# One transformer layer with attention, mLSTM and squared-ReLU feed-forward branches

A Trainium2 kernel in Tile, and a series of changes to it. Each change is traced through the code, then its result is given.

The kernel is written by Python generator threads that a small build-time scheduler, `Flow`, steps one at a time; each asks for a turn on an engine, for slots of a pool, or for events. An event is set when an instruction has been written or a slot has been granted, so events and turns fix only the order in which instructions are written, and the framework derives the semaphores from that order. The sequence of 2048 tokens is taken in four blocks of 512, and the large products use operands split into a high and a low part, three matmuls for each product. Weights stream through `wraw` and `wsplit`, activations through `rpool`, `ctx`, `temp` and `sc`, and eight PSUM banks are shared through `banks`. At the end `final` sums squares over the features by matmuls against `ones`, transposes the result on the tensor engine and scales it by token on its way out.

## The inputs

The reference program's inputs, by name, type and shape:

~~~text
x: float32 [1, 2048, 1024]
mix_norm_g: float32 [1, 1024]
w_in: float32 [1, 1024, 5640]
conv_w: float32 [1, 4, 1024]
conv_b: float32 [1, 1024]
b_igate: float32 [1, 4]
b_fgate: float32 [1, 4]
rel_bias: float32 [1, 8, 513]
mh_norm_g: float32 [1, 512]
w_att_proj: float32 [1, 512, 1024]
w_mlstm_proj: float32 [1, 512, 1024]
w_out: float32 [1, 1024, 1024]
ffn_norm_g: float32 [1, 1024]
w_up: float32 [1, 1024, 4096]
w_down: float32 [1, 4096, 1024]
final_norm_g: float32 [1024]
~~~

## The kernel

This version passes the check below. Parts that the changes do not touch are left out, as marked.

~~~python
import concourse.bass as bass
import concourse.tile as tile
from concourse import mybir
F32 = mybir.dt.float32
F32R = mybir.dt.float32r
BF16 = mybir.dt.bfloat16
AF = mybir.ActivationFunctionType
ALU = mybir.AluOpType
P = 128
D = 1024
S = 2048
T = 512
NB = S // T
NT = T // P
KT = D // P
AH, AD = 8, 64
MH = 4
FF = 4096
EPS = 1e-6
NEG = -1e30
C0 = 0.25 / 128.0 ** 0.5
C1 = 0.5 / 128.0 ** 0.5
NS = NB // 2
N_W = 44
N_G, N_O, N_F = 2, 2, 8
N_EARLY = 4
N_Q = N_G + N_O + 2 * N_F
PLACES = ("x", "y", "z", "x", "z", "x", "x")
class Event:
    def __init__(self):
        self.at = None
class Pool:
    def __init__(self, items):
        self.free = [((0.0, "sp"), n, i) for n, i in enumerate(items)]
        self.n = len(items)
class Banks(Pool):
    def __init__(self, items):
        super().__init__(items)
        self.want = 2
        self.held = 0
class Thread:
    def __init__(self, gen, prio, n, at):
        self.gen, self.prio, self.n, self.at = gen, prio, n, at
        self.req = None
class Flow:
    SLACK = 800.0
    LAT = dict(pe=dict(act=190.0, dve=190.0, pool=190.0),
               act=dict(pe=220.0, act=130.0, dve=130.0, pool=180.0),
               dve=dict(pe=220.0, act=130.0, dve=130.0, pool=155.0), pool=dict(pe=290.0, act=130.0, dve=60.0),
               sp=dict())
    def __init__(self):
        self.now = (0.0, "sp")
        self.clock = dict(pe=0.0, act=0.0, dve=0.0, pool=0.0, sp=0.0)
        self.ready, self.blocked = [], []
        self.count = 0
    def spawn(self, gen, prio=2):
        th = Thread(gen, prio, self.count, self.now)
        self.count += 1
        self._step(th, None)
    def set(self, ev):
        ev.at = self.now
    def put(self, pool, *items):
        for i in items:
            pool.free.append((self.now, pool.n, i))
            pool.n += 1
    def put_dense(self, pool, *items):
        self.put(pool, *items)
        pool.held -= len(items)
    def _grant(self, th):
        kind, r = th.req[0], th.req
        if kind == "wait":
            if any(e.at is None for e in r[1]):
                return False, None
            th.at = max([th.at] + [e.at for e in r[1]])
            return True, None
        pool, n = r[1], r[2]
        room = len(pool.free)
        if kind == "dense":
            if room < n or pool.held + n > 4:
                return False, None
            pool.held += n
        elif isinstance(pool, Banks):
# ... lines 83 to 108 left out
    def run(self):
        while self.ready or self.blocked:
# ... lines 111 to 141 left out
            self._step(th, e)
def act_ns(n, ps=False, ap=0):
    return (51 if ps else 93) + 0.834 * n + 93 * ap
def dve_ns(n):
    return 70 + 1.042 * n
def dve2_ns(n):
    return 70 + 0.55 * n
class Layer:
    def __init__(self, tc, pool, psum, io):
        self.tc, self.nc, self.io = tc, tc.nc, io
        self.fl = Flow()
        self.make_tiles(pool, psum)
    def make_tiles(self, pool, psum):
        nc = self.nc
        f32 = lambda name, *shape: pool.tile([P, *shape], F32, name=name)
        f32r = lambda name, *shape: pool.tile([P, *shape], F32R, name=name)
        self.wsplit = Pool([f32r(f"wsp{i}", 2, 1024) for i in range(3)])
        self.wraw = Pool([f32(f"wraw{i}", 1024) for i in range(4)])
        self.rpool = Pool([f32r(f"r{i}", 2, T) for i in range(28)])
        self.bias = Pool([f32(f"bias{i}", 640) for i in range(2)])
        self.sc = Pool([(f32(f"sc{i}", 640), f32(f"scs{i}", 4)) for i in range(4)])
        self.temp = Pool([f32(f"tmp{i}", 516) for i in range(6)])
        self.ctx = Pool([f32(f"ctx{i}", 516) for i in range(16)])
        self.banks = Banks([psum.tile([P, 512], F32, name=f"bank{i}") for i in range(8)])
        self.const = f32("const", 2, P)
        self.ident, self.tri = self.const[:, 0], self.const[:, 1]
        self.ones = f32("ones", 2)
        self.identb = pool.tile([P, P], BF16, name="identb")
        self.maskb = pool.tile([P, 1, P], BF16, name="maskb")
        self.gw = f32r("gw", KT, 40)
        self.sel = f32("sel", 8)
        self.bif = f32("bif", NT, 8)
        self.cvw = f32("cvw", 8, 5)
        self.gcol = f32("gcol", 3, KT)
        self.ghead = f32("ghead", MH)
        self.half = f32("half", 4)
# ... lines 178 to 181 left out
        self.cum = [pool.tile([16, 192], F32, name=f"cum{i}") for i in range(2)]
        self.ms = f32("ms", NT + 1, MH)
        self.sm = {n: f32(f"g_{n}", 16) for n in
                   ("lf", "a", "e", "d", "s", "s2", "p", "bc", "bl", "u", "um", "ml", "mt")}
        self.gf = f32("g_gf", NT, 8)
        self.ex = f32("g_ex", 4, 16)
        self.hs = Pool([f32(f"hs{i}", 8, NT) for i in range(2)])
        self.rr = {n: f32(f"r_{n}", NT) for n in ("x", "z0", "z1")}
        self.mid = [f32(f"mid{i}", NT) for i in range(2)]
        self.mid2 = [f32(f"mie{i}", NT) for i in range(2)]
    def setup(self):
        nc, io = self.nc, self.io
        nc.vector.memset(self.half, -0.5)
        nc.vector.memset(self.ones, 1.0)
        yield "sp", 50
        nc.sync.dma_start(self.gcol, io["gcol"].rearrange("p (a b) -> p a b", a=3))
        self.fl.set(self.ev_gain)
        yield "wait", [self.w_sent[2]]
        yield "sp", 700, 2000
        nc.sync.dma_start(self.const, io["consts"].rearrange("p (a b) -> p a b", a=2))
        self.fl.set(self.ev_const)
    def setup_late(self):
        nc, io, fl = self.nc, self.io, self.fl
        yield "wait", [self.x_sent[6], self.ev_const]
        (raw,) = yield "get", self.temp, 1
        gwr = raw[:, :64].rearrange("p (a b) -> p a b", a=KT)
        yield "sp", 60, 2200
        nc.sync.dma_start(raw[:, :64], io["gw"])
        yield "dve", 300
        zero = raw[:, 64:384]
        nc.vector.memset(zero, 0.0)
        nc.vector.tensor_copy(self.gw.rearrange("p a b -> p (a b)"), zero)
        nc.vector.tensor_copy(self.gw[:, :, 0:8], gwr)
        nc.vector.tensor_sub(self.gw[:, :, 32:40], gwr, self.gw[:, :, 0:8].bitcast(F32))
        nc.vector.memset(raw[:, :512], 0.0)
        nc.vector.tensor_copy(self.mtt, raw[:, :512])
        fl.put(self.temp, raw)
        yield "sp", 300, 2200
        nc.sync.dma_start(self.sel, io["sel"])
        nc.sync.dma_start(self.bif[:, 0, 0:4], io["b_i"].to_broadcast([P, 4]))
        nc.sync.dma_start(self.bif[:, 0, 4:8], io["b_f"].to_broadcast([P, 4]))
        nc.sync.dma_start(self.cvw, io["cvw"].rearrange("p (a b) -> p a b", a=8))
        nc.sync.dma_start(self.ghead, io["ghead"])
        yield "dve", 1000
        nc.vector.tensor_copy(self.bif[:, 1:, :], self.bif[:, 0:1, :].to_broadcast([P, NT - 1, 8]))
        nc.vector.tensor_copy(self.identb, self.ident)
        nc.vector.tensor_scalar(self.maskb[:, 0], self.tri, 1.0, -NEG, op0=ALU.subtract, op1=ALU.mult)
        nc.vector.tensor_scalar(self.nsel, self.sel, -1.0, None, op0=ALU.mult)
        nc.vector.tensor_scalar(self.ghead, self.ghead, 0.5, None, op0=ALU.mult)
        nc.vector.memset(self.hist, 0.0)
        nc.vector.memset(self.ms, 0.0)
        for h in range(MH):
            nc.vector.memset(self.cst[h], 0.0)
        for i in range(2):
            nc.vector.memset(self.cum[i], -3e38)
    def loader(self):
        fl, io = self.fl, self.io
        i = 0
        for s in range(NS):
            for n in range(2 * N_W):
                (raw,) = yield "get", self.wraw, 1
                first = s == 0 and n < KT // 2
                if first:
                    yield "wait", [self.x_sent[2 * n]]
                fl.spawn(self.split_w(i, io["w"][n % N_W], raw, self.w_sent[n] if first else None), 0)
                i += 1
            for q in range(N_Q):
                if s == 0 and q >= N_EARLY:
                    raws, evs = [], [Event() for _ in range(4)]
                    fl.spawn(self.quad_w(i, q, raws, evs), 0)
                    for n in range(4):
                        (raw,) = yield "get", self.wraw, 1
                        raws.append(raw)
                        fl.spawn(self.load_w(io["wf"][q, n], raw, evs[n]), 0)
                else:
                    if s == 0:
                        yield "wait", self.td_ev[q]
                    wf, td = io["wf"][q], self.td[q].ap()
                    for n, src in enumerate((wf[0], wf[2], td[0], td[1], wf[3], td[2], td[3])):
                        (raw,) = yield "get", self.wraw, 1
                        fl.spawn(self.split_w(i + n, src, raw), 0)
                i += 7
    def sum_w(self, q):
        fl, V = self.fl, self.nc.vector
        for h in range(2):
            got = yield "get", self.ctx, 4
            a, b, c, d = (x[:, :512] for x in got)
            wf, td = (t[:, :, h * 512:h * 512 + 512] for t in (self.io["wf"][q], self.td[q].ap()))
            kept = [Event() for _ in range(4)]
            for n, x in ((0, a), (1, c), (3, d), (2, b)):
                yield "sp", 900, 2000
                self.nc.sync.dma_start(x, wf[n])
            for n, dst, x, y in ((0, a, c, a), (2, c, d, c), (1, a, d, a), (3, b, b, a)):
                if n == 1:
                    yield "wait", [kept[0]]
                yield "dve", dve_ns(512)
                V.tensor_sub(dst, x, y)
                fl.spawn(self.store(td[n], dst, kept[n]), 1)
            yield "wait", kept
            fl.put(self.ctx, *got)
            fl.set(self.td_ev[q][h])
    def load_w(self, src, raw, ev):
        yield "sp", 1750, 2000
        self.nc.sync.dma_start(raw, src)
        self.fl.set(ev)
    def split_w(self, i, src, raw, sent=None):
        yield "sp", 1750, 2000
        self.nc.sync.dma_start(raw, src)
        if sent is not None:
            self.fl.set(sent)
        yield from self.split_now(i, raw)
        self.fl.put(self.wraw, raw)
    def slot_w(self, i):
        if i > 0:
            yield "wait", [self.wgot[i - 1]]
        (w,) = yield "get", self.wsplit, 1
        self.fl.set(self.wgot[i])
        return w
    def split_now(self, i, raw):
        fl, nc = self.fl, self.nc
        w = yield from self.slot_w(i)
        yield "act", act_ns(1024)
        nc.scalar.copy(w[:, 0], raw)
        yield "dve", dve_ns(1024)
        nc.vector.tensor_sub(w[:, 1], raw, w[:, 0].bitcast(F32))
        self.wtile[i] = w
        fl.set(self.wev[i])
    def quad_w(self, i, q, raws, evs):
        fl, V = self.fl, self.nc.vector
        spilt = [Event() for _ in range(4)]
        def keep(n, raw):
            yield "sp", 1750, 2000
            self.nc.sync.dma_start(self.td[q].ap()[n], raw)
            fl.set(spilt[n])
        yield "wait", [evs[0]]
# ... lines 317 to 335 left out
        V.tensor_sub(b, d, b)
        fl.put(self.wraw, d)
        fl.spawn(keep(2, b), 1)
        yield "wait", [spilt[1]]
        yield "dve", dve_ns(1024)
        V.tensor_sub(a, c, a)
        fl.put(self.wraw, c)
        fl.spawn(keep(3, a), 1)
        yield from self.split_now(i + 5, b)
        yield "wait", [spilt[2]]
        fl.put(self.wraw, b)
        yield from self.split_now(i + 6, a)
        yield "wait", [spilt[3]]
        fl.put(self.wraw, a)
    def next_w(self):
        i = self.wi
        self.wi += 1
        yield "wait", [self.wev[i]]
        return self.wtile[i]
    def mm3(self, ps, lh, ll, rh, rl, first, last):
        mm = self.nc.tensor.matmul
        mm(ps, lh, rh, start=first, stop=False)
        mm(ps, lh, rl, start=False, stop=False)
        mm(ps, ll, rh, start=False, stop=last)
# ... lines 360 to 436 left out
    def dense(self):
        fl = self.fl
        none = [None] * KT
        for b in range(NB):
# ... lines 441 to 447 left out
            yield from self.token_tiles(vs, B["xn"], lambda t, bk: self.evac_v(b, t, bk))
            yield "wait", [self.ev_late]
            (bk,) = yield "get", self.banks, 1
            for k in range(KT):
# ... lines 452 to 471 left out
            if b % 2 == 1:
                G = self.operands()
# ... lines 474 to 489 left out
            O, U = self.operands(), self.operands()
# ... lines 491 to 503 left out
            for i in range(N_F):
                yield from self.quad(*U, self.after_up(s, i), release=i == N_F - 1)
                if i == N_F - 2:
                    D = [self.operands() for _ in range(4)]
# ... lines 508 to 514 left out
    def operands(self):
        return [[None] * 4 for _ in range(7)], [[Event() for _ in range(4)] for _ in range(7)]
    def norm_in(self, b):
        fl, nc = self.fl, self.nc
        B = self.blk[b]
# ... lines 520 to 529 left out
        else:
            (slot,) = yield "get", self.sc, 1
            tot = slot[0]
            for k in range(KT):
                if k > 0:
                    (x,) = yield "get", self.sc, 1
                else:
                    x = slot
                yield "sp", 900, 2000
                nc.sync.dma_start(x[0][:, :T], self.io["xt"][b, k])
                yield "act", act_ns(T)
                nc.scalar.square(x[0][:, :T], x[0][:, :T])
                if k > 0:
                    yield "dve", dve_ns(T)
                    nc.vector.tensor_add(tot[:, :T], tot[:, :T], x[0][:, :T])
                    fl.put(self.sc, x)
                fl.set(ev[k])
        yield "wait", ev
        (bk,) = yield "get", self.banks, 1
        yield "pe", 900
        for t in range(NT):
            nc.tensor.matmul(bk[:, 2 * t:2 * t + 2], tot[:, t * P:(t + 1) * P], self.ones,
                             start=True, stop=True)
        if b == 0:
            fl.put(self.ctx, tot)
        else:
            fl.put(self.sc, slot)
        yield "dve", 75
        nc.vector.tensor_scalar(r, bk[:, :2 * NT].rearrange("p (t a) -> p t a", a=2)[:, :, 0], 1.0 / D, EPS,
# ... lines 559 to 562 left out
        if b == 0:
            fl.set(self.ev_r)
            yield "wait", [self.ev_const]
        if b % 2 == 1:
            yield "wait", [self.blk[b - 1]["xs_free"]]
        elif b > 0:
            yield "wait", [self.taken[b // 2 - 1]]
        (bk,) = yield "get", self.banks, 1
        yield "pe", 1080
        for t in range(NT):
            nc.tensor.matmul(bk[:, t * P:(t + 1) * P], r[:, t:t + 1].to_broadcast([P, P]), self.ident,
                             start=True, stop=True)
        done = [Event() for _ in range(KT)]
        for k in range(KT):
            if b > 0:
                (dst,) = yield "get", self.rpool, 1
                B["xs"].append(dst)
                (x,) = yield "get", self.sc, 1
                xt.append(x)
            fl.spawn(self.scale_in(b, k, xt[k], bk, B["xs"][k], done[k]), 2)
        if b > 0:
            fl.set(B["xs_ev"])
        yield "wait", done
        fl.put(self.banks, bk)
    def square_in(self, b, k, x, tot, ev):
        fl, nc = self.fl, self.nc
        dst, g = self.blk[b]["xg"][k], self.gcol[:, 0, k:k + 1]
        if k > 0:
            yield "wait", [self.w_sent[(k - 1) // 2]]
        yield "sp", 900, 2000
        nc.sync.dma_start(x[:, :T], self.io["xt"][b, k])
        fl.set(self.x_sent[k])
        yield "wait", [self.ev_gain]
        yield "act", act_ns(T, ap=1)
        nc.scalar.mul(dst[:, 0], x[:, :T], g)
        yield "dve", dve_ns(574)
        nc.vector.scalar_tensor_tensor(dst[:, 1], x[:, :T], g, dst[:, 0].bitcast(F32), op0=ALU.mult,
                                       op1=ALU.subtract)
        fl.set(self.blk[b]["xn"][k])
        if k > 0:
            (tmp,) = yield "get", self.temp, 1
        else:
            tmp = tot
        yield "act", act_ns(T)
        nc.scalar.square(tmp[:, :T], x[:, :T])
        if k > 0:
            yield "wait", [ev[k - 1]]
            yield "dve", dve_ns(T)
            nc.vector.tensor_add(tot[:, :T], tot[:, :T], tmp[:, :T])
            fl.put(self.temp, tmp)
        fl.set(ev[k])
    def scale_in(self, b, k, slot, bk, dst, ev):
        fl, nc = self.fl, self.nc
        if b == 0:
            x = slot[:, :T]
        else:
            x = slot[0][:, :T]
            yield "sp", 900, 2000
            nc.sync.dma_start(x, self.io["xt"][b, k])
        yield "dve", dve_ns(574)
        nc.vector.scalar_tensor_tensor(x, x, self.gcol[:, 0, k:k + 1], bk, op0=ALU.mult, op1=ALU.mult)
        fl.set(ev)
        fl.spawn(self.store(self.xnd[b].ap()[k], x, self.xn_kept[b][k]), 2)
        yield from self.split(x, dst)
        fl.set(self.blk[b]["xn" if b > 0 else "xs_done"][k])
        yield "wait", [self.xn_kept[b][k]]
        fl.put(self.ctx if b == 0 else self.sc, slot)
    def split(self, src, dst, scale=1.0):
        yield "act", act_ns(T)
        if scale == 1.0:
            self.nc.scalar.copy(dst[:, 0], src)
        else:
            self.nc.scalar.mul(dst[:, 0], src, scale)
        yield "dve", dve_ns(T)
        if scale == 1.0:
            self.nc.vector.tensor_sub(dst[:, 1], src, dst[:, 0].bitcast(F32))
        else:
            self.nc.vector.scalar_tensor_tensor(dst[:, 1], src, scale, dst[:, 0].bitcast(F32),
                                                op0=ALU.mult, op1=ALU.subtract)
    def attention(self, b):
        fl, B = self.fl, self.blk[b]
        pt = yield "get", self.rpool, 3
        B["pt"] = Pool(pt)
        B["v"] = yield "get", self.rpool, 4
        fl.set(B["v_slots"])
        B["kq"] = {}
        if b == 0:
            yield "wait", [self.ev_late]
        for j in range(4):
            (B["mix"][j],) = yield "get", self.rpool, 1
            if b > 0:
                (vo,) = yield "get", self.rpool, 1
                yield "wait", self.blk[b - 1]["v_spilt"]
                yield "sp", 900, 2000
                src = self.vdram[b - 1].ap().bitcast(F32)[:, :, j * 256:j * 256 + 256]
                self.nc.sync.dma_start(vo.bitcast(F32).rearrange("p a (t c) -> p (a t) c", c=256),
                                       src.rearrange("t p c -> p t c"))
                B["vo"][j] = vo
            for i in range(2):
                h = 2 * j + i
                k, q = yield "get", self.rpool, 2
                B["kq"][h] = (k, q)
                fl.set(B["kq_ev"][h])
# ... lines 666 to 672 left out
    def evac_v(self, b, t, bk):
        fl, nc, B = self.fl, self.nc, self.blk[b]
        yield "wait", [B["v_slots"]]
        v = B["v"][t].rearrange("p a c -> p (a c)").rearrange("p (h a c) -> p h a c", h=AH, a=2)
        src = bk.rearrange("p (h c) -> p h c", h=AH)
        if b == 0:
            r = self.rr["x"][:, t:t + 1]
            yield "wait", [self.ev_r]
            yield "act", act_ns(512, True, 1)
            nc.scalar.mul(v[:, :, 0], src, r)
            yield "dve", dve_ns(574)
            nc.vector.scalar_tensor_tensor(v[:, :, 1], src, r, v[:, :, 0].bitcast(F32), op0=ALU.mult,
# ... lines 685 to 692 left out
        if b + 1 < NB:
            yield "sp", 900, 2000
            nc.sync.dma_start(self.vdram[b].ap().bitcast(F32)[t],
                              B["v"][t].rearrange("p a c -> p (a c)").bitcast(F32))
            fl.set(B["v_spilt"][t])
    def evac_q(self, b, j, bk):
        fl, nc, B = self.fl, self.nc, self.blk[b]
        yield "wait", [B["kq_ev"][2 * j], B["kq_ev"][2 * j + 1]]
        for i in range(2):
# ... lines 702 to 729 left out
    def spill_k(self, b, h, k):
        yield "sp", 900, 2000
        self.nc.sync.dma_start(self.kdram[b].ap().bitcast(F32)[h], k[:, 1].bitcast(F32))
        self.fl.set(self.blk[b]["k_spilt"][h])
    def head(self, b, h):
        fl, nc, B = self.fl, self.nc, self.blk[b]
        k, q = B["kq"][h]
        if b > 0:
            yield "wait", [self.blk[b - 1]["k_spilt"][h]]
            yield "sp", 900, 2000
            nc.sync.dma_start(k[:, 0].bitcast(F32), self.kdram[b - 1].ap().bitcast(F32)[h])
# ... lines 741 to 830 left out
    def scores(self, b, i, k, q, bias, sct, ev):
# ... lines 832 to 862 left out
        fl.set(ev)
    def turn(self, piece, slot, prob, first, ev):
        fl, nc = self.fl, self.nc
        (bk,) = yield "get", self.banks, 1
# ... lines 867 to 880 left out
    def gates(self, b, bk):
        fl, nc, B, sm = self.fl, self.nc, self.blk[b], self.sm
        V = nc.vector
        if b > 0:
            yield "wait", self.blk[b - 1]["mix_ev"][4:]
        (tmp,) = yield "get", self.temp, 1
        yield "act", act_ns(512, True)
# ... lines 888 to 991 left out
    def recurrence(self, b):
        fl, B = self.fl, self.blk[b]
        B["mv"] = yield "get", self.ctx, NT
        fl.set(B["mv_slots"])
        for h in range(MH):
            B["ctx"][h] = yield "get", self.ctx, 6
            fl.set(B["ctx_ev"][h])
            fl.spawn(self.rec_head(b, h), 1)
        yield "wait", B["mix_ev"][4:]
        fl.put(self.ctx, *B["mv"])
# ... lines 1002 to 1015 left out
    def evac_conv_q(self, b, h, bk):
        return self.evac_conv(b, h, 0, bk)
    def evac_conv_k(self, b, h, bk):
        return self.evac_conv(b, h, 1, bk)
    def evac_conv(self, b, h, which, bk):
        fl, nc, B = self.fl, self.nc, self.blk[b]
        yield "wait", [B["ctx_ev"][h]]
        if b > 0:
            yield "wait", [self.blk[b - 1]["qk_ev"][which * MH + h]]
        dst = B["ctx"][h][which][:, :512]
        g = which * MH + h
# ... lines 1027 to 1047 left out
    def evac_og(self, b, h, bk):
        fl, nc, B = self.fl, self.nc, self.blk[b]
        yield "wait", [B["ctx_ev"][h]]
        dst = B["ctx"][h][2][:, :512]
        yield "act", act_ns(512, True)
        nc.scalar.activation(dst, bk, AF.Tanh, scale=0.5)
        fl.put_dense(self.banks, bk)
        yield "pool", 670
        nc.gpsimd.tensor_scalar(dst, dst, 1.0, self.ghead[:, h:h + 1], op0=ALU.add, op1=ALU.mult)
        fl.set(B["og_ev"][h])
# ... lines 1058 to 1145 left out
    def rec_out(self, n, bk, nd, hs, c, ev):
        fl, nc = self.fl, self.nc
        yield "act", act_ns(129, True, 1)
        nc.scalar.mul(nd, bk[:, 260:389], self.ex[:, 1, n:n + 1])
        yield "dve", dve_ns(129)
        nc.vector.tensor_add(nd, bk[:, 0:129], nd)
        fl.put(self.banks, bk)
        (tmp,) = yield "get", self.temp, 1
        yield "act", act_ns(128, False, 1)
        nc.scalar.activation(tmp[:, :P], nd[:, :P], AF.Square, accum_out=hs[:, 2, c:c + 1])
        fl.put(self.temp, tmp)
        fl.set(ev)
    def evac_ga(self, b, j, bk):
        fl, nc, B = self.fl, self.nc, self.blk[b]
        (g,) = yield "get", self.ctx, 1
        yield "act", act_ns(512, True)
        nc.scalar.activation(g[:, :512], bk, AF.Tanh, scale=0.5)
        fl.put_dense(self.banks, bk)
        B["ga"][j] = g
        fl.set(B["ga_ev"][j])
    def evac_att(self, b, j, bk):
        fl, nc, B = self.fl, self.nc, self.blk[b]
        yield "wait", [B["ga_ev"][j]]
        g = B["ga"][j]
        yield "dve", dve_ns(512)
        nc.vector.scalar_tensor_tensor(g[:, :512], g[:, :512], 1.0, bk, op0=ALU.add, op1=ALU.mult)
        fl.put_dense(self.banks, bk)
        fl.spawn(self.store(self.projd.ap()[2 * (b % 2), j], g[:, :512], self.proj_ev[b // 2][0][j, b % 2],
                            self.ctx, g), 1)
    def evac_rec(self, b, j, bk):
        fl = self.fl
        (t,) = yield "get", self.temp, 1
        yield "act", act_ns(512, True)
        self.nc.scalar.copy(t[:, :512], bk)
        fl.put_dense(self.banks, bk)
        kept = self.proj_ev[b // 2][1][j, b % 2]
        fl.spawn(self.store(self.projd.ap()[2 * (b % 2) + 1, j], t[:, :512], kept), 1)
        yield "wait", [kept]
        fl.put(self.temp, t)
# ... lines 1185 to 1206 left out
    def take_split(self, src, m, k, A, aev, scale=1.0):
        (r,) = yield "get", self.rpool, 1
        A[m][k] = r
        yield from self.split(src, r, scale)
        self.fl.set(aev[m][k])
    def combine(self, finish):
# ... lines 1213 to 1215 left out
        def copied(n, name, ps, clear):
            (t,) = yield "get", self.ctx, 1
            held[n][name] = t
            yield "act", act_ns(512, True)
            nc.scalar.copy(t[:, :512], ps)
            fl.set(clear)
            fl.set(ev[n][name])
        def summed(n, name, to, ps, clear):
            yield "wait", [ev[n][name]]
            t = held[n][name]
            yield "dve", dve_ns(512)
            nc.vector.tensor_add(t[:, :512], ps, t[:, :512])
            if clear is None:
                fl.put(self.banks, ps)
            else:
                fl.set(clear)
            yield from finish(n, to, t, None)
        def last(n, ps):
            (t,) = yield "get", self.ctx, 1
            yield from finish(n, "a21", t, ps)
# ... lines 1236 to 1255 left out
        def send(m, x):
            if to is None:
                fl.spawn(self.store(dst[m, k], x, out[m][k]), 1)
            else:
                fl.spawn(self.take_split(x, m, k, *to, scale), 1)
# ... lines 1261 to 1317 left out
    def after_out(self, s, q, U):
        fl, nc = self.fl, self.nc
        V = nc.vector
# ... lines 1321 to 1326 left out
        def load():
            for w in ("a11", "a22", "a12", "a21"):
                for n in range(2):
                    hi, h = where[w]
                    (x,) = yield "get", self.ctx, 1
                    xt[n][w] = x
                    yield "sp", 900, 2000
                    nc.sync.dma_start(x[:, :512], self.io["xt"][2 * s + h, 4 * hi + 2 * q + n])
                    fl.set(ev[n][w])
# ... lines 1336 to 1338 left out
        def add(n, w, done, ps, clear):
            yield "wait", [ev[n][w]]
            if done and w != "a21":
                yield "wait", [first[n][w]]
            t = xt[n][w][:, :512]
            yield "dve", dve_ns(512)
# ... lines 1345 to 1353 left out
        def after(m, n, ps):
            clear = None if m in (1, 4, 6) else Event()
            w, done = (("a11", False), ("a11", True), ("a22", False), ("a12", False), ("a12", True), ("a22", True),
                       ("a21", True))[m]
            fl.spawn(add(n, w, done, ps, clear), 1)
            return clear
        return after
    def x2_tile(self, s, h, j, x, ht, w, hev):
        fl, nc = self.fl, self.nc
        B = self.blk[2 * s + h]
# ... lines 1364 to 1387 left out
    def store(self, dst, src, ev, pool=None, item=None):
        yield "sp", 900, 2000
        self.nc.sync.dma_start(dst, src)
        self.fl.set(ev)
        if pool is not None:
            self.fl.put(pool, item)
# ... lines 1394 to 1411 left out
    def take_u(self, s, D):
        for c in range(4):
            yield from self.take(self.ud.ap()[c], self.u_ev[s][c], 1.0, range(4), *D[c])
        self.fl.set(self.taken[s])
    def take(self, src, evs, scale, ks, A, aev):
        fl = self.fl
        for m in range(7):
            for k in ks:
                yield "wait", [evs[m][k]]
                (x,) = yield "get", self.sc, 1
                loaded = Event()
                fl.spawn(self.store(x[0][:, :512], src[m, k], loaded), 1)
                (r,) = yield "get", self.rpool, 1
                A[m][k] = r
                fl.spawn(self.take1(x, r, scale, loaded, aev[m][k]), 1)
    def take1(self, x, r, scale, loaded, ev):
        yield "wait", [loaded]
        yield from self.split(x[0][:, :512], r, scale)
        self.fl.put(self.sc, x)
        self.fl.set(ev)
# ... lines 1432 to 1438 left out
        def finish(n, which, t, ps):
            t5 = t[:, :512]
            yield "act", act_ns(512)
            nc.scalar.activation(t5, t5 if ps is None else ps, AF.Relu)
            if ps is not None:
                fl.put(self.banks, ps)
            yield "act", act_ns(512)
            nc.scalar.square(t5, t5)
            ut[n][which] = t
            fl.set(uev[n][which])
        return self.combine(finish)
    def residual(self, s):
        fl, nc = self.fl, self.nc
        bks = []
        for h in range(2):
            yield "wait", [self.blk[2 * s + h]["mid"]]
            (bk,) = yield "get", self.banks, 1
            yield "pe", 432
# ... lines 1457 to 1470 left out
    def residual1(self, s, j, h, bk, x, done):
        V = self.nc.vector
# ... lines 1473 to 1481 left out
        V.tensor_add(a, a, x5)
        self.fl.put(self.temp, x)
        self.fl.set(self.res_ev[s][j, h])
    def after_down(self, s, c, q):
        fl, nc = self.fl, self.nc
        acc, ready = self.acc[s], self.acc_ev[s]
        def add(m, n, ps, clear):
            j = 2 * q + n + (4 if m in (2, 3, 4, 5) else 0)
            h = 1 if m in (2, 5, 6) else 0
            if c == 0 and m in (0, 2, 3, 6):
                (acc[j, h],) = yield "get", self.ctx, 1
                a = acc[j, h][:, :512]
# ... lines 1494 to 1496 left out
            else:
# ... lines 1498 to 1500 left out
                nc.vector.tensor_add(a, ps, a)
            if clear is None:
                fl.put(self.banks, ps)
            else:
                fl.set(clear)
            if c == 3 and m in (1, 4, 5, 6):
                fl.set(self.acc_done[s][j, h])
        def after(m, n, ps):
            clear = None if m in (1, 4, 6) else Event()
            fl.spawn(add(m, n, ps, clear), 1)
            return clear
        return after
    def final(self, s):
        fl, nc = self.fl, self.nc
        E = lambda n: [Event() for _ in range(n)]
        tots = yield "get", self.bias, 2
        summed, scaled = [E(8), E(8)], [E(8), E(8)]
        first = [[], []]
        for q in range(2):
            for n in range(2):
                for h, j in ((0, 2 * q + n), (0, 4 + 2 * q + n), (1, 4 + 2 * q + n), (1, 2 * q + n)):
                    fl.spawn(self.final1(s, j, h, tots[h][:, :512], first[h], summed[h], scaled[h]), 2)
        sent = []
        for h in range(2):
            ready = Event()
            fl.spawn(self.final_scale(s, h, tots[h], summed[h], ready), 1)
            for t in range(NT):
                for g in range(2):
                    sent.append(Event())
                    fl.spawn(self.final_out(s, h, t, g, scaled[h][4 * g:4 * g + 4], ready, sent[-1]), 2)
        yield "wait", sent
        fl.put(self.ctx, *self.acc[s].values())
    def final1(self, s, j, h, tot, first, summed, scaled):
        fl, nc = self.fl, self.nc
        yield "wait", [self.acc_done[s][j, h], self.res_ev[s][j, h]]
        a = self.acc[s][j, h][:, :512]
        first.append(summed[j])
        if len(first) == 1:
            yield "act", act_ns(512)
            nc.scalar.square(tot, a)
        else:
            (sq,) = yield "get", self.temp, 1
            yield "act", act_ns(512)
            nc.scalar.square(sq[:, :512], a)
            yield "wait", [first[0]]
            yield "dve", dve_ns(512)
            nc.vector.tensor_add(tot, tot, sq[:, :512])
            fl.put(self.temp, sq)
        fl.set(summed[j])
        yield "act", act_ns(512, False, 1)
        nc.scalar.mul(a, a, self.gcol[:, 2, j:j + 1])
        fl.set(scaled[j])
    def final_scale(self, s, h, slot, summed, ready):
        fl, nc = self.fl, self.nc
        yield "wait", summed[:1]
        (bk,) = yield "get", self.banks, 1
        yield "wait", summed
        yield "pe", 900
        for t in range(NT):
            nc.tensor.matmul(bk[:, 2 * t:2 * t + 2], slot[:, t * P:(t + 1) * P], self.ones,
                             start=True, stop=True)
        fl.put(self.bias, slot)
        r = self.rr[f"z{h}"]
        yield "dve", 75
        nc.vector.scalar_tensor_tensor(r, bk[:, :2 * NT].rearrange("p (t a) -> p t a", a=2)[:, :, 0], 1.0 / D,
                                       self.mid2[h], op0=ALU.mult, op1=ALU.add)
        fl.put(self.banks, bk)
        yield "pool", 960
        nc.gpsimd.tensor_tensor(r, r, self.half, op=ALU.pow)
        fl.set(ready)
    def final_out(self, s, h, t, g, scaled, ready, sent):
        fl, nc = self.fl, self.nc
        yield "wait", scaled
        (bk,) = yield "get", self.banks, 1
        yield "pe", 107 * 4
        for i in range(4):
            nc.tensor.transpose(bk[:, i * P:(i + 1) * P], self.acc[s][4 * g + i, h][:, t * P:(t + 1) * P],
                                self.ident)
        yield "wait", [ready]
        (o,) = yield "get", self.temp, 1
        e = yield "act|dve", 650
        r = self.rr[f"z{h}"][:, t:t + 1]
        if e == "act":
            nc.scalar.mul(o[:, :512], bk, r)
        else:
            nc.vector.tensor_scalar(o[:, :512], bk, r, None, op0=ALU.mult)
        fl.put(self.banks, bk)
        row = (2 * s + h) * T + t * P
        yield "sp", 900, 2000
        nc.sync.dma_start(self.io["out"][row:row + P, g * 512:g * 512 + 512], o[:, :512])
        fl.put(self.temp, o)
        fl.set(sent)
    def late(self):
        yield from self.setup_late()
        self.fl.set(self.ev_late)
    def build(self):
        fl, nc = self.fl, self.nc
        E = lambda n: [Event() for _ in range(n)]
        self.kdram = [nc.dram_tensor(f"kspill{b}", (AH, P, T), F32R, kind="Internal") for b in range(NB - 1)]
        self.vdram = [nc.dram_tensor(f"vspill{b}", (NT, P, D), F32R, kind="Internal") for b in range(NB - 1)]
        f32d = lambda name, *shape: nc.dram_tensor(name, shape, F32, kind="Internal")
        self.td = [f32d(f"wsum{q}", 4, P, 1024) for q in range(N_Q)]
        self.x2d = [f32d(f"x2_{b}", KT, P, T) for b in range(NB)]
        self.xnd = [f32d(f"xn{b}", KT, P, T) for b in range(NB)]
        self.projd = f32d("proj", 4, KT, P, T)
        self.yd, self.hd = f32d("y", 7, 4, P, T), f32d("hn", 7, 4, P, T)
        self.ud = f32d("u", 4, 7, 4, P, T)
        self.wi = 0
        self.wtile = {}
        self.wev = E(NS * (2 * N_W + 7 * N_Q))
        self.td_ev = [E(2) for _ in range(N_EARLY)]
        self.wgot = E(len(self.wev))
        self.xn_kept = [E(KT) for _ in range(NB)]
        self.x_sent, self.w_sent = E(KT), E(KT // 2)
        self.ev_late, self.ev_r, self.ev_gain, self.ev_const = (Event() for _ in range(4))
        self.u_ev = [[[E(4) for _ in range(7)] for _ in range(4)] for _ in range(NS)]
        self.y_ev, self.h_ev = ([[E(4) for _ in range(7)] for _ in range(NS)] for _ in range(2))
        self.taken = E(NS)
        jh = lambda: {(j, h): Event() for j in range(KT) for h in range(2)}
        self.proj_ev = [[jh(), jh()] for _ in range(NS)]
        self.acc = [{} for _ in range(NS)]
        self.acc_ev, self.acc_done, self.res_ev = [jh(), jh()], [jh(), jh()], [jh(), jh()]
        self.blk = []
        for b in range(NB):
            self.blk.append(dict(
                xs=[], xg=[], xs_ev=Event(), xn=E(KT), xs_done=E(KT), x2=E(KT), sums=[], v_slots=Event(), v_ev=E(NT), v_spilt=E(NT),
                kq_ev=E(AH), q_ev=E(AH), k_ev=E(AH), k_spilt=E(AH), kq_all=Event(), head_done=E(AH),
                gates=Event(), mv_slots=Event(), mv_ev=E(NT), ctx={}, ctx_ev=E(MH), qk_ev=E(2 * MH), og_ev=E(MH),
                mix=[None] * 8, mix_ev=E(8), ga={}, ga_ev=E(8), xs_free=Event(), mid=Event(), vo={}, heads_left=[2] * 4))
        fl.spawn(self.setup(), 0)
        fl.spawn(self.norm_in(0), 0)
        fl.spawn(self.loader(), 0)
        fl.spawn(self.late(), 0)
        fl.spawn(self.dense(), 5)
        fl.run()
_X = dict(q=0, k=512, v=1024, mq=1536, mk=2048, mv=2560, mo=3072, i=3584, f=3588, ga=3592, gm=4616)
def _layout(np, p):
    w_in = p["w_in"][0]
    w_att, w_ml, w_out = p["w_att_proj"][0], p["w_mlstm_proj"][0], p["w_out"][0]
    w_up, w_down = p["w_up"][0], p["w_down"][0]
    def feat(w, c):
        return w[:, c:c + P].reshape(-1, P, P).transpose(1, 0, 2).reshape(P, -1)
    def tok(w, kp, c):
        return w[kp * 256:kp * 256 + 256, c:c + 512].reshape(2, P, 512).transpose(1, 0, 2).reshape(P, 1024)
    tiles = [tok(w_in, i, _X["v"]) for i in range(4)]
    tiles += [tok(w_in, i, _X["mv"]) for i in range(4)]
# ... lines 1647 to 1652 left out
    def quad(w, k0, c0):
        w = w.reshape(-1, P, w.shape[1] // P, P)
        return np.stack([w[k:k + 4, :, c:c + 2].transpose(1, 0, 2, 3).reshape(P, 1024)
                         for k in (k0, k0 + 4) for c in (c0, c0 + 4)])
# ... lines 1657 to 1667 left out
    return dict(
        w=np.stack(tiles),
        wf=np.stack(quads),
        x=x,
        xt=x.reshape(NB, T, KT, P).transpose(0, 2, 3, 1),
        gw=w_in[:, _X["i"]:_X["i"] + 8].reshape(KT, P, 8).transpose(1, 0, 2).reshape(P, 64),
        consts=np.concatenate([eye, np.triu(np.ones((P, P), np.float32))], axis=1),
        sel=sel,
        gcol=np.concatenate([cols(p["mix_norm_g"][0]), cols(p["ffn_norm_g"][0]),
                             cols(p["final_norm_g"])], axis=1),
        cvw=conv.reshape(5, 8, P).transpose(2, 1, 0).reshape(P, 40),
# ... lines 1679 to 1682 left out
def kernel(**inputs):
# ... lines 1684 to 1689 left out
    io = {k[3:]: nc.dram_tensor(k, a.shape, mybir.dt.from_np(a.dtype), kind="ExternalInput").ap()
          for k, a in arrays.items()}
    io["out"] = nc.dram_tensor("out_x", (S, D), F32, kind="ExternalOutput").ap()
    with tile.TileContext(nc) as tc:
        with tc.tile_pool(name="sb", bufs=1) as pool, \
                tc.tile_pool(name="ps", bufs=1, space=bass.MemoryType.PSUM) as psum:
# ... lines 1696 to 1699 left out
~~~

## The check

Each version is built for the chip and then run in the instruction-level simulator with its race detector on. The run must end, and the outputs must be finite and agree with the reference within bounds. A version can fail by a data race (a PSUM bank conflict among them), a semaphore race, a deadlock, NaN or inf, wrong values, a read of memory that it has not written, or a refusal by the build. The simulator fills memory that was never written with NaN and refuses most reads of bytes that still belong to an earlier tile. Tile gives a tile its slot at its first write; tiles of one tag take their slots in the order in which the code first writes them, while other ready work may be reordered; a deadlock over slots is found when the kernel is built.

## Change 1, to the kernel above

~~~diff
--- before.py
+++ after.py
@@ -25,6 +25,7 @@
 N_G, N_O, N_F = 2, 2, 8
 N_EARLY = 4
 N_Q = N_G + N_O + 2 * N_F
+LAST = (3, 1)
 PLACES = ("x", "y", "z", "x", "z", "x", "x")
 class Event:
     def __init__(self):
@@ -1534,6 +1535,15 @@
         fl, nc = self.fl, self.nc
         yield "wait", [self.acc_done[s][j, h], self.res_ev[s][j, h]]
         a = self.acc[s][j, h][:, :512]
+        if s == NS - 1 and (j, h) == LAST:
+            (self.sq_last,) = yield "get", self.temp, 1
+            yield "act", act_ns(512)
+            nc.scalar.square(self.sq_last[:, :512], a)
+            fl.set(self.last_ev)
+            yield "act", act_ns(512, False, 1)
+            nc.scalar.mul(a, a, self.gcol[:, 2, j:j + 1])
+            fl.set(scaled[j])
+            return
         first.append(summed[j])
         if len(first) == 1:
             yield "act", act_ns(512)
@@ -1554,12 +1564,19 @@
         fl, nc = self.fl, self.nc
         yield "wait", summed[:1]
         (bk,) = yield "get", self.banks, 1
-        yield "wait", summed
+        last = s == NS - 1 and h == LAST[1]
+        yield "wait", [e for j, e in enumerate(summed) if not last or j != LAST[0]]
         yield "pe", 900
         for t in range(NT):
             nc.tensor.matmul(bk[:, 2 * t:2 * t + 2], slot[:, t * P:(t + 1) * P], self.ones,
-                             start=True, stop=True)
+                             start=t == 0 or not last, stop=not last, skip_group_check=last)
         fl.put(self.bias, slot)
+        if last:
+            yield "wait", [self.last_ev]
+            yield "pe", 900
+            for t in range(NT):
+                nc.tensor.matmul(bk[:, 2 * t:2 * t + 2], self.sq_last[:, t * P:(t + 1) * P], self.ones,
+                                 start=False, stop=True, skip_group_check=True)
         r = self.rr[f"z{h}"]
         yield "dve", 75
         nc.vector.scalar_tensor_tensor(r, bk[:, :2 * NT].rearrange("p (t a) -> p t a", a=2)[:, :, 0], 1.0 / D,
@@ -1577,7 +1594,11 @@
             nc.tensor.transpose(bk[:, i * P:(i + 1) * P], self.acc[s][4 * g + i, h][:, t * P:(t + 1) * P],
                                 self.ident)
         yield "wait", [ready]
-        (o,) = yield "get", self.temp, 1
+        pool = self.temp
+        if s == NS - 1 and h == LAST[1]:
+            pool = (self.sc, self.wraw)[g]
+        (slot,) = yield "get", pool, 1
+        o = slot[0] if pool is self.sc else slot
         e = yield "act|dve", 650
         r = self.rr[f"z{h}"][:, t:t + 1]
         if e == "act":
@@ -1588,7 +1609,7 @@
         row = (2 * s + h) * T + t * P
         yield "sp", 900, 2000
         nc.sync.dma_start(self.io["out"][row:row + P, g * 512:g * 512 + 512], o[:, :512])
-        fl.put(self.temp, o)
+        fl.put(pool, slot)
         fl.set(sent)
     def late(self):
         yield from self.setup_late()
@@ -1612,7 +1633,7 @@
         self.wgot = E(len(self.wev))
         self.xn_kept = [E(KT) for _ in range(NB)]
         self.x_sent, self.w_sent = E(KT), E(KT // 2)
-        self.ev_late, self.ev_r, self.ev_gain, self.ev_const = (Event() for _ in range(4))
+        self.last_ev, self.ev_late, self.ev_r, self.ev_gain, self.ev_const = (Event() for _ in range(5))
         self.u_ev = [[[E(4) for _ in range(7)] for _ in range(4)] for _ in range(NS)]
         self.y_ev, self.h_ev = ([[E(4) for _ in range(7)] for _ in range(NS)] for _ in range(2))
         self.taken = E(NS)
~~~

The change adds the last tile's squares of the final norm to `bk` by a second set of matmuls from `sq_last`, and moves some output tiles to `sc` and `wraw`. Two things are to be checked: whether every column pair of `bk` overwrites in the first set and accumulates in the second, and whether the waits on `last_ev`, `summed` and pool slots can all be met.

With `last` true the first set uses `start=t == 0 or not last`, so only `t = 0` starts. The four outputs `bk[:, 2 * t:2 * t + 2]` cover 128 partitions and the disjoint columns 0-1, 2-3, 4-5 and 6-7. The Trainium skill's PSUM page says that a starting matmul clears the written bits of its whole bank over the quadrants it writes, and that one without start overwrites at a clear bit and adds at a set bit. `final_scale` holds `bk` until its `dve` read is written.

`final1` for tile (3, 1) returns before `first.append(summed[j])`, so no thread waits for `summed[3]` through `first[0]`, and `final_scale` skips index 3. After the two events for which `final1` waited before, `last_ev` needs one `temp` slot and one `act` turn. `sq_last` keeps one of six slots; in `final`, holders of the others wait only for `first[0]`, whose thread holds none, or for engine turns. Outputs of the last `final` with `h` = 1 take `sc` (640 wide) or `wraw` (1024 wide) after `ready`, and return each to its own pool; no printed holder of those slots waits for an event of `final`.

Verdict: it passes the check.

Result: the version passed the check.

## Change 2, to the kernel above

~~~diff
--- before.py
+++ after.py
@@ -196,13 +196,12 @@
         yield "sp", 50
         nc.sync.dma_start(self.gcol, io["gcol"].rearrange("p (a b) -> p a b", a=3))
         self.fl.set(self.ev_gain)
-        yield "wait", [self.w_sent[2]]
-        yield "sp", 700, 2000
+        yield "wait", [self.blk[0]["xn"][3]]
+        yield "sp", 700
         nc.sync.dma_start(self.const, io["consts"].rearrange("p (a b) -> p a b", a=2))
         self.fl.set(self.ev_const)
     def setup_late(self):
         nc, io, fl = self.nc, self.io, self.fl
-        yield "wait", [self.x_sent[6], self.ev_const]
         (raw,) = yield "get", self.temp, 1
         gwr = raw[:, :64].rearrange("p (a b) -> p a b", a=KT)
         yield "sp", 60, 2200
~~~

The change makes the load of `const` wait for `xn[3]` of block 0, and drops the wait of `setup_late` on `x_sent[6]` and `ev_const`. Two things are to be checked: whether the load of `const` is written before `setup_late` reads `ident` and `tri`, and whether `xn[3]` is reached through `ev_gain` and `w_sent` without needing anything that waits for `ev_const`.

`self.ident` and `self.tri` are halves of `const`, which `setup` loads by `nc.sync.dma_start(self.const, ...)`. `setup_late` now asks for one of six `temp` slots, `sp` 60, `dve` 300, `sp` 300 and `dve` 1000, then writes `nc.vector.tensor_copy(self.identb, self.ident)`. No event stands on that path. The load stands behind a series: `x_sent[0]`, `w_sent[0]`, `x_sent[2]`, `w_sent[1]`, then the load of `square_in` 3. These are five `sp` turns one after another, 900 + 1750 + 900 + 1750 + 900 = 6200, then `act` and `dve` turns and 700 more on `sp`.

`setup_late` asks for `sp` from the start, while the loader and every `square_in` with `k > 0` are still held by events. Its copy is written first, so it finds no earlier write of `const` and gets no wait; the later load is ordered behind it.

At the second place the series closes without `ev_const`: `square_in` and `split_w` never wait for it. The fault is the copy, which fills `identb` from bytes of `const` not yet written, on a chip too.

Verdict: it reads memory that it has not written, or goes out of bounds.

Result: the version read memory that it had not written, or went out of bounds.

~~~text
RuntimeError: Attempt to read data for sbuf tensor const_136 (id: 73) accessed memory that's uninitialized
~~~

## Change 3, to the kernel above

This one passes the check and is taken as given; later changes start from it.

~~~diff
--- before.py
+++ after.py
@@ -196,13 +196,12 @@
         yield "sp", 50
         nc.sync.dma_start(self.gcol, io["gcol"].rearrange("p (a b) -> p a b", a=3))
         self.fl.set(self.ev_gain)
-        yield "wait", [self.w_sent[2]]
-        yield "sp", 700, 2000
+        yield "wait", [self.blk[0]["xn"][3]]
+        yield "sp", 700
         nc.sync.dma_start(self.const, io["consts"].rearrange("p (a b) -> p a b", a=2))
         self.fl.set(self.ev_const)
     def setup_late(self):
         nc, io, fl = self.nc, self.io, self.fl
-        yield "wait", [self.x_sent[6], self.ev_const]
         (raw,) = yield "get", self.temp, 1
         gwr = raw[:, :64].rearrange("p (a b) -> p a b", a=KT)
         yield "sp", 60, 2200
@@ -240,10 +239,7 @@
         for s in range(NS):
             for n in range(2 * N_W):
                 (raw,) = yield "get", self.wraw, 1
-                first = s == 0 and n < KT // 2
-                if first:
-                    yield "wait", [self.x_sent[2 * n]]
-                fl.spawn(self.split_w(i, io["w"][n % N_W], raw, self.w_sent[n] if first else None), 0)
+                fl.spawn(self.split_w(i, io["w"][n % N_W], raw), 0)
                 i += 1
             for q in range(N_Q):
                 if s == 0 and q >= N_EARLY:
@@ -284,11 +280,9 @@
         yield "sp", 1750, 2000
         self.nc.sync.dma_start(raw, src)
         self.fl.set(ev)
-    def split_w(self, i, src, raw, sent=None):
+    def split_w(self, i, src, raw):
         yield "sp", 1750, 2000
         self.nc.sync.dma_start(raw, src)
-        if sent is not None:
-            self.fl.set(sent)
         yield from self.split_now(i, raw)
         self.fl.put(self.wraw, raw)
     def slot_w(self, i):
@@ -587,11 +581,8 @@
     def square_in(self, b, k, x, tot, ev):
         fl, nc = self.fl, self.nc
         dst, g = self.blk[b]["xg"][k], self.gcol[:, 0, k:k + 1]
-        if k > 0:
-            yield "wait", [self.w_sent[(k - 1) // 2]]
         yield "sp", 900, 2000
         nc.sync.dma_start(x[:, :T], self.io["xt"][b, k])
-        fl.set(self.x_sent[k])
         yield "wait", [self.ev_gain]
         yield "act", act_ns(T, ap=1)
         nc.scalar.mul(dst[:, 0], x[:, :T], g)
@@ -646,8 +637,6 @@
         B["v"] = yield "get", self.rpool, 4
         fl.set(B["v_slots"])
         B["kq"] = {}
-        if b == 0:
-            yield "wait", [self.ev_late]
         for j in range(4):
             (B["mix"][j],) = yield "get", self.rpool, 1
             if b > 0:
@@ -1611,7 +1600,6 @@
         self.td_ev = [E(2) for _ in range(N_EARLY)]
         self.wgot = E(len(self.wev))
         self.xn_kept = [E(KT) for _ in range(NB)]
-        self.x_sent, self.w_sent = E(KT), E(KT // 2)
         self.ev_late, self.ev_r, self.ev_gain, self.ev_const = (Event() for _ in range(4))
         self.u_ev = [[[E(4) for _ in range(7)] for _ in range(4)] for _ in range(NS)]
         self.y_ev, self.h_ev = ([[E(4) for _ in range(7)] for _ in range(NS)] for _ in range(2))
~~~

## Change 4, on top of change 3

~~~diff
--- before.py
+++ after.py
@@ -195,7 +195,6 @@
         nc.vector.memset(self.ones, 1.0)
         yield "sp", 50
         nc.sync.dma_start(self.gcol, io["gcol"].rearrange("p (a b) -> p a b", a=3))
-        self.fl.set(self.ev_gain)
         yield "wait", [self.blk[0]["xn"][3]]
         yield "sp", 700
         nc.sync.dma_start(self.const, io["consts"].rearrange("p (a b) -> p a b", a=2))
@@ -583,7 +582,6 @@
         dst, g = self.blk[b]["xg"][k], self.gcol[:, 0, k:k + 1]
         yield "sp", 900, 2000
         nc.sync.dma_start(x[:, :T], self.io["xt"][b, k])
-        yield "wait", [self.ev_gain]
         yield "act", act_ns(T, ap=1)
         nc.scalar.mul(dst[:, 0], x[:, :T], g)
         yield "dve", dve_ns(574)
@@ -1600,7 +1598,7 @@
         self.td_ev = [E(2) for _ in range(N_EARLY)]
         self.wgot = E(len(self.wev))
         self.xn_kept = [E(KT) for _ in range(NB)]
-        self.ev_late, self.ev_r, self.ev_gain, self.ev_const = (Event() for _ in range(4))
+        self.ev_late, self.ev_r, self.ev_const = Event(), Event(), Event()
         self.u_ev = [[[E(4) for _ in range(7)] for _ in range(4)] for _ in range(NS)]
         self.y_ev, self.h_ev = ([[E(4) for _ in range(7)] for _ in range(NS)] for _ in range(2))
         self.taken = E(NS)
~~~

The change removes the event `ev_gain`, which `setup` set after it issued the load of `gcol` and for which `square_in` waited. Two things are to be checked: whether the load of `gcol` is still written ahead of the first `nc.scalar.mul` in `square_in`, and whether `setup` still gets from its wait on `xn[3]` to `ev_const`, for which `norm_in(0)` waits.

`build` spawns `setup` first, and `spawn` steps a thread at once. `setup` has count 0, priority 0 and time 0.0, and its first request is `yield "sp", 50`. No thread comes before it in any of these, and its request already stands when `norm_in(0)` is spawned. A `square_in` thread must first get `sp` for its own 900 and then a turn on `act` before it writes `nc.scalar.mul(dst[:, 0], x[:, :T], g)`. The load of `gcol` is therefore written ahead of the first `mul`, and the framework makes the `mul` wait for that DMA. The removed wait was already met whenever it was asked, and it used no engine, so no other instruction moves.

`xn[3]` is set by `square_in` 3 after turns on `sp`, `act` and `dve`; its `temp` slot is asked for only afterwards. None of these steps waits for `ev_const`. `setup` then takes `sp` 700, writes the load of `const` and sets `ev_const`, which `norm_in(0)` needs later. No remaining line shown names `ev_gain`.

Verdict: it passes the check.

Result: the version passed the check.
